# A change to a kernel

A Trainium2 kernel in raw Bass. Each change is traced through the code before it is run; then its result is given, and at the end why.

## The inputs

From the reference program:

~~~python
D_MODEL = 1024
BATCH = 1
SEQ = 512
DEPTH = 2
N_MIXERS = 2
N_RET = (DEPTH + 1) // 2
N_S5 = DEPTH // 2
RET_HEADS = 4
RET_DK = D_MODEL // RET_HEADS
RET_DV = 2 * RET_DK
RET_QK = RET_HEADS * RET_DK
RET_V = RET_HEADS * RET_DV
RET_PROJ = 2 * RET_QK + 2 * RET_V
RET_CHUNK = 128
ROPE_BASE = 10000.0
S5_GROUP = 16
S5_GROUPS = D_MODEL // S5_GROUP
S5_STATE = 64
DT_MIN = 1e-3
DT_MAX = 1e-1
D_FF = 2816
CONV_W = 3
EPS = 1e-6
GRID_W = 64
CTX_LEN = 256
N_FOURIER_GROUPS = 4
FOURIER_GROUP_DIM = D_MODEL // 8
FOURIER_WIDTH = N_FOURIER_GROUPS * FOURIER_GROUP_DIM
N_SGU_HEADS = 4
SGU_HEAD_DIM = D_MODEL // 8
SGU_WIDTH = N_SGU_HEADS * SGU_HEAD_DIM
CHUNK = 128
EVEN_IN_WIDTH = FOURIER_WIDTH + 2 * SGU_WIDTH
EVEN_OUT_WIDTH = FOURIER_WIDTH + SGU_WIDTH
NA_HEADS = 16
NA_HEAD_DIM = D_MODEL // NA_HEADS
WIN_H = 8
WIN_W = 16
N_MOD = 6
NEG_INF = -1e30
N_EVEN = (DEPTH + 1) // 2
N_ODD = DEPTH // 2
_drawn_inputs = setup_inputs
def setup_inputs(seed=0):
    out = dict(first_inputs(seed))
    for name, value in second_inputs(seed + 1).items():
        if name != "x":
            out[name + "_2"] = value
    return out
def setup_inputs(seed=0):
    import zlib
    import numpy as np
    out = dict(_drawn_inputs(seed))
    spreads = {}
    factors = {'s5_lam_re': 8.0,
     's5_c_im': 2.816,
     'ffn_conv_b': 5.138,
     'even_b_s_2': 3.402,
     'odd_q_g_2': 8.0,
     'odd_k_g_2': 8.0,
     'odd_rpb_2': 8.0,
     'ffn_conv_b_2': 8.0}
    for name, (base, spread) in spreads.items():
        noise = np.random.default_rng([zlib.crc32(name.encode()), seed]).standard_normal(out[name].shape)
        drawn = base * np.exp(spread * noise) if base else spread * noise
        out[name] = __import__('jax').numpy.asarray(drawn.astype(out[name].dtype))
    for name, factor in factors.items():
        out[name] = (out[name] * factor).astype(out[name].dtype)
    return out
~~~

## The kernel

This version passes the check below. Parts that the changes do not touch are left out, as marked.

~~~python
import math
from contextlib import ExitStack
import numpy as np
import concourse.bass as bass
from concourse import mybir
F = mybir.dt.float32
R = mybir.dt.float32r
B16 = mybir.dt.bfloat16
I32 = mybir.dt.int32
ALU = mybir.AluOpType
ACT = mybir.ActivationFunctionType
AX = mybir.AxisListType.X
P = 128
L = 512
LC = 256
NF = 22
# ... lines 17 to 30 left out
PLAN = []
for _u0, _n in [(0, 64), (64, 66), (130, 24), (154, 66), (220, 20), (220, 20), (240, 66), (240, 66),
                (306, 8), (314, 16), (314, 16), (330, 8), (338, 66)]:
    PLAN += range(_u0, _u0 + _n)
NR, NH, NA = 4, 3, 3
SETS = [[(0, 0)], [(1, 0)], [(2, 1), (4, 2)], [(3, 1), (5, 2)]]
LAYER_OF = [0, 1, 2, 3, 2, 3]
def ada_when(a):
    if a < 48:
        return 1 + (a - 16) * 3 // 2
    if a < 96:
        return 49 + (a - 48) * 3 // 2
# ... lines 43 to 51 stand in the diff
        return a // 48, i % 2, i // 2
    if i < 24:
# ... lines 54 to 62 left out
    def up(self, *names, by=1):
        self.n += by
        for name in names:
            self.at[name] = self.n
        return by
class Nothing:
    def then_inc(self, handle, by):
        return self
# ... lines 71 to 74 left out
        self.unit = -1
        self.pos = 8
        self.split = 0
# ... lines 78 to 80 left out
        self.side = []
    def wait_ge(self, signal, name):
        if self.e is not None:
            self.wait_own(signal, signal.at[name])
    def wait_own(self, signal, value):
        if self.e is not None and value > self.met.get(signal, 0):
            self.met[signal] = value
            self.e.wait_ge(signal.h, value)
    def matmul(self, out, lhsT, rhs, start, stop):
        return Nothing() if self.e is None else self.e.matmul(out, lhsT, rhs, start=start, stop=stop)
    def transpose(self, out, in_, identity):
        return Nothing() if self.e is None else self.e.transpose(out, in_, identity)
    def activation(self, out, in_, func, **k):
        return Nothing() if self.e is None else self.e.activation(out, in_, func, **k)
    def tensor_tensor(self, out, a, b, op):
        return Nothing() if self.e is None else self.e.tensor_tensor(out, a, b, op)
    def tensor_scalar(self, out, a, s0, s1, op0, op1=None):
# ... lines 98 to 100 left out
    def tensor_tensor_reduce(self, out, a, b, scale, start, op0, op1, total):
        return Nothing() if self.e is None else self.e.tensor_tensor_reduce(out, a, b, scale, start, op0, op1, total)
    def scalar_tensor_tensor(self, out, in0, scalar, in1, op0, op1):
        return Nothing() if self.e is None else self.e.scalar_tensor_tensor(out=out, in0=in0, scalar=scalar, in1=in1, op0=op0, op1=op1)
    def tensor_copy(self, out, in_):
        return Nothing() if self.e is None else self.e.tensor_copy(out, in_)
# ... lines 107 to 110 left out
    def reciprocal(self, out, in_):
        return Nothing() if self.e is None else self.e.reciprocal(out, in_)
    def memset(self, out, value):
        return Nothing() if self.e is None else self.e.memset(out, value)
    def dma_start(self, out, in_):
        return Nothing() if self.e is None else self.e.dma_start(out, in_)
    def step(self):
        self.ended += 1
        if self.beside is not None:
            self.beside(self)
        for g in list(self.side):
            if next(g, None) is None:
                self.side.remove(g)
# ... lines 124 to 128 left out
def build(nc, d):
    top = ExitStack()
    with top:
        n_tensors = [0]
        def sb(stack, name, shape, dt=F):
            n_tensors[0] += 1
            return stack.enter_context(nc.sbuf_tensor(f"{name}_{n_tensors[0]}", shape, dt))
        signals = []
        def sig(name):
            signals.append(Signal(top.enter_context(nc.semaphore(name))))
            return signals[-1]
        bk = [top.enter_context(nc.psum_tensor(f"bk{i}", [P, 512], F)) for i in range(8)]
        X = sb(top, "X", [P, 8, L])
        pv = sb(top, "pv", [P, NPV])
# ... lines 143 to 153 stand in the diff
        wk = [sb(top, "wk", [P, L]) for _ in range(5)]
        ssq = sb(top, "ssq", [P, L])
# ... lines 156 to 161 stand in the diff
            at, width = CC[name]
            return cst[:, at:at + width]
        def mod(ms, part, j):
            return mods[:, ms, 8 * part + j:8 * part + j + 1]
        class Mem:
            pass
        re, tb, f0, s5, f1, ev, ec, f2, c2, od, f3 = (Mem() for _ in range(11))
# ... lines 169 to 190 left out
            f0.gh, f0.gl = sb(sc, "gh", [P, HALF, L], R), sb(sc, "gl", [P, HALF, L], R)
        with ExitStack() as sc:
# ... lines 193 to 196 left out
            s5.T = sb(sc, "T", [P, 2, 2, 8, 64])
# ... lines 198 to 206 stand in the diff
            CX = sb(sc, "CX", [P, 8, LC])
            with ExitStack() as s2:
# ... lines 209 to 221 left out
                        m.gh, m.gl = sb(s3, "gh", [P, HALF, t], R), sb(s3, "gl", [P, HALF, t], R)
# ... lines 223 to 231 left out
                od.st = sb(s2, "st", [P, 8, 4])
        with ExitStack() as sc:
            f3.gh, f3.gl = sb(sc, "gh", [P, HALF, L], R), sb(sc, "gl", [P, HALF, L], R)
        tb.KT = [wk[4][0:16, :], ssq[0:16, :]]
        tb.lo, tb.hi = (t[:, :].rearrange("p (a q k) -> p a q k", a=2, k=8) for t in (wk[4], ssq))
# ... lines 237 to 243 left out
        od.ot = [cs[:, 1, 512 * n:512 * n + 512] for n in range(2)]
        od.MK = [wk[2][:, 0:256], wk[3][:, 0:384], wk[2][:, 256:512]]
# ... lines 246 to 264 stand in the diff
        act_wh, act_evac, act_half, act_step = sig("act_wh"), sig("act_evac"), sig("act_half"), sig("act_step")
        dve_wl, dve_evac, dve_half, dve_step = sig("dve_wl"), sig("dve_evac"), sig("dve_half"), sig("dve_step")
        dve_x, dve_mod = sig("dve_x"), sig("dve_mod")
        pool_step = sig("pool_step")
# ... lines 269 to 271 left out
        in_pos, in_bc, in_ctx = sig("in_pos"), sig("in_bc"), sig("in_ctx")
# ... lines 273 to 276 left out
        to_zero = sig("to_zero")
        in_EB, in_T = [sig(f"in_EB{i}") for i in range(6)], [sig(f"in_T{i}") for i in range(2)]
# ... lines 279 to 284 stand in the diff
        def ada_place(a):
            if a < 14:
                return first[a], in_first[a]
            return ar[(a - 14) % NA][:, :], in_ada[(a - 14) % NA]
        def columns(o, i):
            return o.rearrange("p (b r c) -> p b r c", b=4, c=16), i.rearrange("p (r b c) -> p b r c", b=4, c=16)
        def pe_claim(e, b, freed):
            if b in e.bank:
                e.wait_ge(*e.bank[b])
            e.bank[b] = freed
# ... lines 295 to 303 left out
        def pe_gemm(e, name, n_out, nk, xh, xl, ready, t, banks, freed, fresh=False, first=0):
# ... lines 305 to 378 left out
        def pe_norm_two(e):
# ... lines 380 to 384 left out
            for b, st, s in ((3, "fin", wk[1]), (6, "evx", wk[3])):
                e.wait_ge(act_step, ("sq", st, 7))
                e.matmul(bk[b][:, :], con("one1024"), s[:, :], False, True).then_inc(pe_norm.h, pe_norm.up((st, 7)))
        def pe_lead(e, st, names, freed):
# ... lines 389 to 399 stand in the diff
                            pe_norm_two(e)
                        else:
                            pe_norm_sum(e, st, L)
# ... lines 403 to 414 stand in the diff
                        i.then_inc(pe_side.h, pe_side.up(("lead", st, k)))
                e.step()
        def pe_halves(st):
            def ready(e, k):
                e.wait_ge(act_half, ("h", st, k))
                e.wait_ge(dve_half, ("h", st, k))
            return ready
        def pe_ret(e):
            ready = pe_halves("ret")
            xh, xl = lambda k: HH[:, k, :], lambda k: HL[:, k, :]
            th, tl = lambda k, tt: HH[:, k, tt * 128:tt * 128 + 128], lambda k, tt: HL[:, k, tt * 128:tt * 128 + 128]
            def project(h):
                for w in range(2):
                    pe_gemm(e, ("qk", h, w), 2, 8, xh, xl, ready, L, [2 * w, 2 * w + 1],
                            lambda m: (dve_step, ("rot", h, w, 4 + m)), fresh=(h == 0 and w == 0))
                pe_gemm_tok(e, ("v", h), 4, th, tl, ready, [0, 1, 2, 3], lambda tt: (act_evac, ("v", h, tt)))
                pe_gemm(e, ("g", h), 4, 8, xh, xl, ready, L, [0, 1, 2, 3], lambda m: (act_evac, ("g", h, m)))
# ... lines 432 to 521 left out
        def pe_s5(e):
            def project(u):
                pe_gemm(e, ("u", u), 2, 8, lambda k: HH[:, k, :], lambda k: HL[:, k, :], pe_halves("s5"), L, [2 * (u % 2), 2 * (u % 2) + 1],
                        lambda m: (act_evac, ("u", 2 * u + m)), fresh=(u == 1))
# ... lines 526 to 538 left out
            def outputs(qr):
# ... lines 540 to 542 left out
                for n in range(2):
                    e.wait_ge(in_EB[2 + n], ("M", 2 * qr + n))
                    for gg in range(8):
                        c1 = 256 * n + 64 * (gg // 2)
                        e.matmul(bk[banks[gg % 2]][:, c1:c1 + 64], s5.EB[:, 2 + n, gg * 128:gg * 128 + 128], s5.Ux[:, 16 * qr + 8 * n + gg, :], n == 0 and gg < 2, False)
                e.wait_ge(dve_step, ("z", qr))
                for n in range(2):
                    e.wait_ge(in_EB[4 + n], ("F", 2 * qr + n))
                    for q in range(4):
                        for ri in range(2):
                            for hf in range(2):
                                c0, c1, rows = (4 * ri + q) * 128, 256 * n + 64 * q, slice(64 * hf, 64 * hf + 64)
                                i = e.matmul(bk[banks[hf]][:, c1:c1 + 64], s5.EB[rows, 4 + n, c0:c0 + 128], s5.z[rows, qr % 2, ri, 4 * n + q, :], False, n + ri == 2 and q == 3)
                                if n + ri == 2 and q == 3:
# ... lines 557 to 567 stand in the diff
            outputs(2)
# ... lines 569 to 572 left out
        def pe_even(e, st, v, hh, hl, t):
            nt = t // 128
            xh, xl = lambda k: hh[:, k, :t], lambda k: hl[:, k, :t]
# ... lines 576 to 698 left out
        def pe_norm_late(e, st, t, units=0):
            for _ in range(units):
                yield True
            pe_norm_sum(e, st, t)
            yield True
        def pe_program(e):
# ... lines 705 to 710 left out
            e.side.append(tables)
            pe_ffn(e, "ffn0", f0, x_h, x_l, L)
# ... lines 713 to 719 stand in the diff
            e.side.append(pe_norm_late(e, "fc2", LC))
# ... lines 721 to 736 left out
        def act_split(e):
            u = e.split
            e.split += 1
            e.wait_ge(in_raw[u % NR], u)
# ... lines 741 to 746 stand in the diff
                m0 = first + 2
                for _ in range(2):
                    e.unit += 1
                    while e.split < min(e.unit + 2, len(PLAN)):
# ... lines 751 to 766 stand in the diff
        def act_cond(e, k):
            e.wait_ge(in_cond[k], "cond")
            e.activation(cs[:, k, :], cs[:, k, :], ACT.Silu).then_inc(act_step.h, act_step.up(("cond", k)))
        def act_square(e, st, src, j, t, after, direct=False):
            for w in after:
                e.wait_ge(*w)
            dst = norm_ring(st, t)[j % 2] if direct or j else ssq
            if direct and j >= 2:
                e.wait_ge(pe_norm, (st, j - 2))
            if not direct and j >= 3:
                e.wait_ge(pool_step, ("sq", st, j - 2))
            e.activation(dst[:, :t], src[:, j, :t], ACT.Square).then_inc(act_step.h, act_step.up(("sq", st, j)))
        def act_square_two(e, m):
            e.wait_ge(dve_x, ("ffn1", 1, m))
            for st, s, ring, gain in (("fin", ssq, wk[0:2], 1.0), ("evx", wk[4], wk[2:4], vec("fng", m))):
                if m >= 3:
                    e.wait_ge(pool_step, ("sq", st, m - 2))
                e.activation((ring[m % 2] if m else s)[:, :], X[:, m, :], ACT.Square, scale=gain).then_inc(act_step.h, act_step.up(("sq", st, m)))
        def act_lead(e, st, j):
            xh, _, ms, (shift, scale) = LEAD[st]
            if j == 0:
                wait_mod(e, LAYER_OF[ms], shift)
# ... lines 789 to 798 stand in the diff
            if st == "evx":
                e.wait_ge(dve_step, ("mean", st))
                e.activation(wk[4][:, :], wk[2][:, :], ACT.Sqrt).then_inc(act_step.h, act_step.up(("root", st)))
            else:
                act_root(e, st, L)
            act_adv(e, 1)
# ... lines 805 to 824 stand in the diff
        def act_norm(e, st, t, ms, parts, dh):
            act_root(e, st, t)
            if st != "ret":
                wait_mod(e, LAYER_OF[ms], parts[0])
# ... lines 829 to 914 left out
        def act_ffn(e, st, f, li, t, causal, nxt):
            for half in range(2):
                for jj in range(HALF):
                    j = half * HALF + jj
                    tm, pr = f.tm[j % 2][:, :t], f.pr[j % 2][:, :t]
                    def evac(m):
# ... lines 921 to 931 left out
                        if half:
# ... lines 933 to 941 stand in the diff
                    if nxt[0] in LEAD:
                        if st == "ffn0":
# ... lines 944 to 976 left out
        def act_s5(e):
            def evac(m):
                e.wait_ge(pe_main, ("u", m // 2, m % 2))
                if m >= 4:
                    e.wait_ge(to_U[m // 2 - 2], "u")
                e.activation(s5.uS[:, m % 4, :, :].rearrange("p s c -> p c s"), bk[m % 4][:, :].rearrange("p (c s) -> p c s", s=8), ACT.Copy
                             ).then_inc(act_evac.h, act_evac.up(("u", m)))
            def result(qr):
                for hf in range(2):
                    e.wait_ge(pe_side, ("F", qr, hf))
                    e.activation(s5.Yx[:, 16 * qr + hf:16 * qr + 16:2, :], bk[[6, 6, 0, 2][qr] + hf][:, :].rearrange("p (g c) -> p g c", c=64), ACT.Copy
                                 ).then_inc(act_evac.h, act_evac.up(("y", qr, hf)))
            def halve(qr):
                for m in (2 * qr, 2 * qr + 1):
                    e.wait_ge(in_Y[qr], "Yf")
# ... lines 992 to 1004 stand in the diff
            halve(1)
            result(3)
# ... lines 1007 to 1018 left out
        def act_even(e, st, v, hh, t, nxt, src):
            nt = t // 128
            def evac(m):
                e.wait_ge(pe_main, (st, "fu", m))
                dst, f = (v.fT[:, m, :], ACT.Copy) if m < 4 else (v.U[:, m - 4, :], ACT.Gelu_apprx_tanh)
                e.activation(dst, bk[m % 4][:, :t], f).then_inc(act_evac.h, act_evac.up((st, "fu", m)))
# ... lines 1025 to 1033 stand in the diff
            for tt in range(nt):
                e.wait_ge(pe_main, (st, "v", tt))
# ... lines 1036 to 1057 left out
        def act_odd(e):
# ... lines 1059 to 1067 left out
                    def evac(w):
                        i = i0 + m + w
                        e.wait_ge(pe_main, ("qkv", i0 + m, w))
                        if i >= 2:
                            e.wait_ge(dve_step, ("qk", i - 2))
                        b = (m + w) % 4
                        e.activation(qf[i % 2][:, :t], bk[b][:, :t], ACT.Copy).then_inc(act_step.h, act_step.up(("qf", i)))
                        e.activation(sq[i % 2][:, :t], bk[b][:, :t], ACT.Square).then_inc(act_step.h, act_step.up(("qsq", i)))
                        late.append((i, t))
                        if len(late) > 1:
                            finish()
# ... lines 1079 to 1126 left out
                if 0 <= i - 2 < 64:
                    turns(i - 2)
# ... lines 1129 to 1135 stand in the diff
                if j % 2:
                    yield True
            for _ in range(2):
                yield True
            yield from act_norm(e, "evc", LC, 4, (0, 1), CH)
# ... lines 1141 to 1190 left out
        def dve_split(e):
            u = e.split
            e.split += 1
            e.wait_ge(act_wh, u)
            e.tensor_tensor(wl[u % NH][:, :], raw[u % NR][:, :], wh[u % NH][:, :].bitcast(F), ALU.subtract).then_inc(dve_wl.h, dve_wl.up(u))
        def dve_gemm(e, n_out, nk, evac, fresh=False, first=0):
            m0 = first
            if fresh:
                m0 = first + 2
                for _ in range(2):
                    e.unit += 1
                    while e.split < min(e.unit + 2, len(PLAN)):
# ... lines 1203 to 1208 stand in the diff
                dve_adv(e, nk)
                evac(m)
        def dve_bias(e):
            for layer in range(4):
                for part in (1, 4):
                    b = vec(f"adab{layer}", 8 * part, 8)
                    if layer < 2:
                        e.tensor_scalar(b, b, 1.0, None, ALU.add).then_inc(dve_mod.h, dve_mod.up("bias"))
# ... lines 1217 to 1226 stand in the diff
                if dve_mod.n >= dve_mod.at.get("bias", 0) + 2:
# ... lines 1228 to 1234 stand in the diff
        def dve_rs(e, st, t):
# ... lines 1236 to 1265 stand in the diff
                e.wait_ge(pe_norm, ("fin", 7))
                e.wait_ge(pe_norm, ("evx", 7))
                e.tensor_scalar(wk[2][:, :], bk[3][:, :], EPS, EPS, ALU.add, ALU.mult).then_inc(dve_step.h, dve_step.up(("mean", "fin")))
                e.wait_ge(dve_step, ("mean", "fin"))
                e.tensor_tensor(wk[2][:, :], wk[2][:, :], bk[6][:, :], ALU.add).then_inc(dve_step.h, dve_step.up(("mean", "evx")))
# ... lines 1271 to 1274 left out
            for j in range(8):
                if j < 7:
                    scaled(j + 1)
                e.wait_ge(act_half, ("h", st, j))
                e.scalar_tensor_tensor(HL[:, j, :], wk[j % 4][:, :], mod(ms, shift, j), HH[:, j, :].bitcast(F), ALU.add, ALU.subtract
# ... lines 1280 to 1293 stand in the diff
                e.wait_ge(dve_step, ("rs", st))
                o, x, r = ring[j % 4], src[:, j, :t], wk[4][:, :t]
                if st == "ret":
                    e.wait_ge(dve_mod, (0, 1, j))
# ... lines 1298 to 1301 left out
                    e.tensor_scalar(o, o, mod(ms, parts[1], j), None, ALU.mult).then_inc(dve_step.h, dve_step.up(("sc", st, j)))
                    return
                e.scalar_tensor_tensor(o, x, mod(ms, parts[1], j), r, ALU.mult, ALU.mult).then_inc(dve_step.h, dve_step.up(("sc", st, j)))
# ... lines 1305 to 1327 left out
        def dve_add(e, name, src, X_, m, t, b, ms, part, before=None):
# ... lines 1329 to 1362 left out
                        def up(i):
                            return dve_step.h, dve_step.up(("rot", h, w, i))
# ... lines 1365 to 1425 left out
        def dve_ffn(e, st, f, li, ms, X_, t, causal, nxt=None):
            for half in range(2):
                for jj in range(HALF):
                    j = half * HALF + jj
                    tm, pr = f.tm[j % 2][:, :t], f.pr[j % 2][:, :t]
                    def evac(m):
# ... lines 1432 to 1446 left out
                        e.tensor_tensor(pr, tm, ps[:, :t], ALU.mult).then_inc(dve_evac.h, dve_evac.up((st, "up", j, 1)))
                        if half:
# ... lines 1449 to 1457 stand in the diff
                    wait_mod(e, 2, 1)
                    e.tensor_tensor(A8[:, 1, 0:8], mods[:, 2, 8:16], vec("fng", 0, 8), ALU.mult).then_inc(dve_step.h, dve_step.up(("gain", "evx")))
                    e.wait_ge(dve_step, ("gain", "evx"))
# ... lines 1461 to 1468 left out
            def up(*names):
                return dve_step.h, dve_step.up(*names)
# ... lines 1471 to 1570 left out
        def dve_s5(e):
            def states(qr):
# ... lines 1573 to 1575 left out
                def up(*names):
                    return dve_step.h, dve_step.up(*names)
# ... lines 1578 to 1601 left out
                if qr >= 2:
                    e.wait_ge(pe_side, ("F", qr - 2, 1))
                e.wait_ge(pool_step, "z0")
                e.wait_ge(dve_step, ("p", qr, 1))
                e.tensor_tensor(s5.z[:, qr % 2, 0, :, 1:64], x[0], x[1], ALU.subtract).then_inc(*up())
                e.wait_ge(dve_step, ("p", qr, 2))
                e.tensor_tensor(s5.z[:, qr % 2, 1, :, 1:64], x[2], x[3], ALU.add).then_inc(*up(("z", qr)))
# ... lines 1609 to 1618 stand in the diff
                low(qr)
            for m in range(8):
                def evac(w):
# ... lines 1622 to 1631 left out
                    e.tensor_tensor(xs, xs, s[:, :].rearrange("p (s c) -> p s c", s=8), ALU.add).then_inc(dve_x.h, dve_x.up(("s5", m)))
                    dve_end(e, "ffn1", m, 8)
                dve_gemm(e, 2, 8, evac, fresh=(m == 0))
        def dve_even(e, st, v, hh, hl, X_, t, ms):
            nt = t // 128
# ... lines 1637 to 1643 stand in the diff
                sqv = v.Ac[:, tt % 2, 0:2, :].rearrange("p a b -> p (a b)")
# ... lines 1645 to 1666 left out
        def dve_odd(e):
# ... lines 1668 to 1678 left out
                    def evac(w):
                        late.append((i0 + m + w, t, to, gain))
                        if len(late) > 1:
                            finish()
# ... lines 1683 to 1741 left out
            def add(m):
                dve_add(e, ("odd", m), ("odd", "out", m), X, m, L, m % 4, 3, 2)
# ... lines 1744 to 1750 stand in the diff
            e.beside = dve_beside
# ... lines 1752 to 1791 left out
        def pool_square_tile(e, st, to, ring, j, t):
            e.wait_ge(act_step, ("sq", st, j))
# ... lines 1794 to 1803 stand in the diff
                for j in range(1, 4):
# ... lines 1805 to 1816 left out
        def pool_tables(e):
            def up(*names):
                return pool_step.h, pool_step.up(*names)
# ... lines 1820 to 1840 left out
            own(1)
# ... lines 1842 to 1847 stand in the diff
                tr, ti = (T[:, 512 * n:512 * n + 512].rearrange("p (q a b) -> p q a b", a=8, b=8) for n in range(2))
# ... lines 1849 to 1886 left out
            for bt in range(8):
# ... lines 1888 to 1900 left out
                for ri in range(2):
                    e.wait_ge(act_step, ("E", bt, ri))
                    e.dma_start(E_d[bt, :, ri * 512:ri * 512 + 512], tb.stg[:, ri, :]).then_inc(to_E[ri].h, to_E[ri].up(bt, by=16))
                e.wait_ge(in_dd[bt % 2], bt)
                for hf in range(2):
                    K = tb.KT[hf].rearrange("p (g n) -> p g n", n=128)
                    e.wait_ge(act_step, ("K", bt, hf))
# ... lines 1908 to 1913 stand in the diff
                e.dma_start(M_d[16 * s:16 * s + 16, :, :], K_d[:, :, 112 - 16 * s:240 - 16 * s]).then_inc(to_M.h, to_M.up("M", by=16))
        def pool_s5(e):
            def load(n, src, name):
                e.dma_start(s5.EB[:, n, :], src).then_inc(in_EB[n].h, in_EB[n].up(name, by=16))
# ... lines 1918 to 2014 left out
        def pool_program(e):
# ... lines 2016 to 2021 left out
            pool_square(e, "ffn0", L)
            pool_tables(e)
# ... lines 2024 to 2029 stand in the diff
            e.wait_ge(dve_x, ("ffn1", 1, 7))
            e.dma_start(CX[:, :, :], d["ctx"]).then_inc(in_ctx.h, in_ctx.up("ctx", by=16))
# ... lines 2032 to 2034 left out
            e.wait_ge(pe_main, ("evx", "out", 7))
# ... lines 2036 to 2041 stand in the diff
        def sync_ada(e, a):
            to, s = ada_place(a)
            e.dma_start(to, d["ada"][a]).then_inc(s.h, s.up(a, by=16))
# ... lines 2045 to 2111 left out
def _weights(i):
# ... lines 2113 to 2126 left out
    gl = _fm(i["s5_w_glu"][0])
# ... lines 2128 to 2139 left out
    return np.ascontiguousarray(np.concatenate(out))
def _ada(i):
# ... lines 2142 to 2147 stand in the diff
    conv = lambda w: np.concatenate([_cols(w[k].reshape(-1)) for k in range(3)], axis=1)
    parts = {
# ... lines 2150 to 2158 left out
    return np.ascontiguousarray(np.concatenate([parts[n] for n in PV], axis=1))
# ... lines 2160 to 2177 left out
    st = np.clip(qc - 8, 0, 48)
# ... lines 2179 to 2187 left out
def _arrays(i):
    a = dict(_const())
    a["x"] = i["x"][0].T.reshape(8, 128, L).transpose(1, 0, 2)
    a["ctx"] = i["ctx_2"][0].T.reshape(8, 128, LC).transpose(1, 0, 2)
    a["pos"] = i["pos"][0]
# ... lines 2193 to 2198 stand in the diff
    a["ddiag"] = np.zeros((16, 64, 16), np.float32)
    a["ddiag"][np.arange(16), :, np.arange(16)] = i["s5_d"][0].reshape(64, 16).T
# ... lines 2201 to 2223 left out
~~~

## The check

Each version is built for the chip and then run in the instruction-level simulator with its race detector on. The run must end, and the outputs must be finite and agree with the reference within bounds. A version can fail by a data race, a semaphore race, a deadlock, NaN or inf, wrong values, a read of memory that it has not written, or a refusal by the build. The simulator fills memory that was never written with NaN and refuses most reads of bytes that still belong to an earlier tile.

## Change 1, to the kernel above

~~~diff
--- before.py
+++ after.py
@@ -43,9 +43,20 @@
     if a < 144:
         return 122 + (a - 96) * 15 // 8
     return 214 + (a - 144) * 3
+LEADS = {"ffn0": (0, (3, 4)), "s5": (1, (0, 1)), "ffn1": (1, (3, 4)), "evx": (2, (0, 1)), "ffn3": (3, (3, 4))}
+SEQ, WHEN = [], []
+for _a in range(192):
+    SEQ.append(_a)
+    WHEN.append(ada_when(_a))
+    for _st, _at in (("ffn0", 52), ("s5", 84), ("ffn1", 106), ("evx", 130), ("ffn3", 191)):
+        if _a == _at:
+            SEQ += [(_st, _n) for _n in range(3)]
+            WHEN += [ada_when(_a) + 1] * 3
+            WHEN[-3:] = [max(WHEN[-3:])] * 3
 ADA_AT = {}
-for _a in range(16, 192):
-    ADA_AT.setdefault(ada_when(_a), []).append(_a)
+for _p in range(16, len(SEQ)):
+    WHEN[_p] = max(WHEN[_p], WHEN[_p - 1])
+    ADA_AT.setdefault(WHEN[_p], []).append(_p)
 def ada_part(a):
     i = a % 48
     if i < 16:
@@ -143,11 +154,10 @@
         cst = sb(top, "cst", [P, NCC])
         mods = sb(top, "mods", [P, 6, 48])
         cs = sb(top, "cs", [P, 3, 1024])
-        HHx = sb(top, "HH", [P, 8, L + 2], R)
+        HH = sb(top, "HH", [P, 8, L], R)
         with ExitStack() as sc:
-            Yf = sb(sc, "Yf", [P, 8, L + 2])[:, :, 0:L]
-        HLx = sb(top, "HL", [P, 8, L + 2], R)
-        HH, HL = HHx[:, :, 0:L], HLx[:, :, 0:L]
+            Yf = sb(sc, "Yf", [P, 8, L])
+        HL = sb(top, "HL", [P, 8, L], R)
         raw = [sb(top, f"raw{i}", [P, 1024]) for i in range(NR)]
         wh = [sb(top, f"wh{i}", [P, 1024], R) for i in range(NH)]
         wl = [sb(top, f"wl{i}", [P, 1024], R) for i in range(NH)]
@@ -156,6 +166,7 @@
         ar = [sb(top, f"ar{i}", [P, 1024]) for i in range(NA)]
         rest = sb(top, "rest", [P, 2, 1024], B16)
         A8 = sb(top, "A8", [P, 3, 32])
+        led = sb(top, "led", [P, 32])
         def vec(name, i=0, n=1):
             return pv[:, PV[name][0] + i:PV[name][0] + i + n]
         def con(name):
@@ -198,9 +209,6 @@
             s5.rho = sb(sc, "rho", [P, 2, 8, 64])
             s5.v = sb(sc, "v", [P, 2, 8, 64])
             s5.z = sb(sc, "z", [P, 2, 2, 8, 64])
-        for m in (f1, f3):
-            with ExitStack() as sc:
-                m.xh, m.xl = sb(sc, "xh", [P, 8, L + 2], R), sb(sc, "xl", [P, 8, L + 2], R)
         with ExitStack() as sc:
             f1.gh, f1.gl = sb(sc, "gh", [P, HALF, L], R), sb(sc, "gl", [P, HALF, L], R)
         with ExitStack() as sc:
@@ -246,19 +254,20 @@
         od.Bh = [wk[n][:, 0:384] for n in range(2)]
         od.VAR = [(0, 256, 128), (256, 384, 0), (640, 256, 0)]
         E_d = nc.dram_tensor("E_d", (8, P, 1024), F, kind="Internal").ap()
+        S_d = nc.dram_tensor("S_d", (len(LEADS), 1024), F, kind="Internal").ap()
         F_d = nc.dram_tensor("F_d", (P, 8, 1024), F, kind="Internal").ap()
         K_d = nc.dram_tensor("K_d", (16, 64, 240), F, kind="Internal").ap()
         M_d = nc.dram_tensor("M_d", (P, 64, 128), F, kind="Internal").ap()
         T_d = nc.dram_tensor("T_d", (P, 4, 1024), F, kind="Internal").ap()
         U_d = nc.dram_tensor("U_d", (1024, 8, 64), F, kind="Internal").ap()
         Y_d = nc.dram_tensor("Y_d", (1024, 8, 64), F, kind="Internal").ap()
-        LEAD = {"ffn0": (HHx, HLx, 0, (3, 4)), "s5": (HHx, HLx, 1, (0, 1)), "ffn1": (f1.xh, f1.xl, 1, (3, 4)),
-                "evx": (HHx, HLx, 2, (0, 1)), "ffn3": (f3.xh, f3.xl, 3, (3, 4))}
+        LEAD = {st: ((f1.gh, f1.gl) if st == "ffn1" else (f3.gh, f3.gl) if st == "ffn3" else (HH, HL)) + LEADS[st] for st in LEADS}
         def lead_scale(st, j):
             _, _, ms, (_, part) = LEAD[st]
             return A8[:, 1, j:j + 1] if st == "evx" else mod(ms, part, j)
-        def lead_bank(m):
-            return bk[m][:, 0:256], bk[4 + m][:, 0:258]
+        def lead_shift(st, m):
+            n = 2 * list(LEADS).index(st) + m
+            return led[:, n:n + 1]
         def norm_ring(st, t):
             return [cs[:, 1, 256 * n:256 * n + 256] for n in range(4)] if st == "odc" else [w[:, :t] for w in wk[0:4]]
         pe_main, pe_norm, pe_side = sig("pe_main"), sig("pe_norm"), sig("pe_side")
@@ -279,6 +288,7 @@
         to_T, in_dd = [sig(f"to_T{i}") for i in range(2)], [sig(f"in_dd{i}") for i in range(2)]
         to_U, in_U = [sig(f"to_U{i}") for i in range(4)], [sig(f"in_U{i}") for i in range(4)]
         to_Y, in_Y = [sig(f"to_Y{i}") for i in range(4)], [sig(f"in_Y{i}") for i in range(4)]
+        to_S = sig("to_S")
         out_sem = sig("out_sem")
         def wait_mod(e, layer, part):
             e.wait_ge(dve_mod, (layer, part, 7))
@@ -389,11 +399,6 @@
             xh, xl = LEAD[st][0:2]
             for m in range(2):
                 pe_claim(e, m, freed(m))
-                pe_claim(e, 4 + m, (dve_step, ("fix", st, m)))
-            e.wait_ge(act_half, ("l", st, "shift"))
-            e.wait_ge(dve_half, ("l", st, "shift"))
-            for m in range(2):
-                left, right = lead_bank(m)
                 for k in range(8):
                     if m == 0 and k == 5:
                         if st == "evx":
@@ -403,12 +408,9 @@
                     h, lo = pe_enter(e)
                     e.wait_ge(act_half, ("l", st, k))
                     e.wait_ge(dve_half, ("l", st, k))
-                    e.matmul(left, h, xh[:, k, 0:256], k == 0, False)
-                    e.matmul(right, h, xh[:, k, 256:514], k == 0, False)
-                    e.matmul(left, h, xl[:, k, 0:256], False, False)
-                    e.matmul(right, h, xl[:, k, 256:514], False, False)
-                    e.matmul(left, lo, xh[:, k, 0:256], False, k == 7)
-                    i = e.matmul(right, lo, xh[:, k, 256:514], False, k == 7)
+                    e.matmul(bk[m][:, :], h, xh[:, k, :], k == 0, False)
+                    e.matmul(bk[m][:, :], h, xl[:, k, :], False, False)
+                    i = e.matmul(bk[m][:, :], lo, xh[:, k, :], False, k == 7)
                     if k == 7:
                         i.then_inc(pe_main.h, pe_main.up(names[m], ("unit", e.unit)))
                     elif m == 1:
@@ -557,11 +559,11 @@
                                     i.then_inc(pe_side.h, pe_side.up(("F", qr, hf)))
             pe_lead(e, "s5", [("u", 0, m) for m in range(2)], lambda m: (act_evac, ("u", m)))
             project(1)
+            project(2)
             states(0)
-            project(2)
+            project(3)
             states(1)
             outputs(0)
-            project(3)
             states(2)
             outputs(1)
             states(3)
@@ -713,7 +715,7 @@
             e.drain(tables)
             pe_s5(e)
             pe_ffn(e, "ffn1", f1, x_h, x_l, L)
-            e.side.append(pe_norm_late(e, "evc", LC, 6))
+            e.side.append(pe_norm_late(e, "evc", LC, 9))
             pe_even(e, "evx", ev, HH, HL, L)
             e.side.append(pe_norm_late(e, "fx2", L))
             pe_even(e, "evc", ec, CH, CL, LC)
@@ -741,6 +743,9 @@
             if u >= NH:
                 e.wait_ge(pe_main, ("unit", u - NH))
             e.activation(wh[u % NH][:, :], raw[u % NR][:, :], ACT.Copy).then_inc(act_wh.h, act_wh.up(u))
+        def act_ahead(e):
+            if e.split < min(e.unit + 3, len(PLAN)):
+                act_split(e)
         def act_gemm(e, n_out, nk, evac, fresh=False, first=0):
             m0 = first
             if fresh:
@@ -751,16 +756,25 @@
                         act_split(e)
                 e.step()
                 evac(first)
+                act_ahead(e)
                 evac(first + 1)
                 e.step()
             for m in range(m0, n_out):
                 act_adv(e, nk)
                 evac(m)
-        def act_ada_load(e, a):
-            if a < 192:
-                e.wait_ge(dve_mod, ("unit", a - NA))
-                to, s = ada_place(a)
-                e.dma_start(to, d["ada"][a]).then_inc(s.h, s.up(a, by=16))
+        def act_ada_load(e, p):
+            if p < len(SEQ):
+                e.wait_ge(dve_mod, ("unit", p - NA))
+                to, s = ada_place(p)
+                if SEQ[p] in range(192):
+                    src = d["ada"][SEQ[p]]
+                else:
+                    st, n = SEQ[p]
+                    i = list(LEADS).index(st)
+                    if n == 0:
+                        e.wait_ge(to_S, st)
+                    src = d["lead"][2 * i + n - 1] if n else S_d[i].partition_broadcast(P)
+                e.dma_start(to, src).then_inc(s.h, s.up(p, by=16))
         def act_beside(e):
             for a in ADA_AT.get(e.ended - 1, ()):
                 act_ada_load(e, a + NA)
@@ -789,10 +803,8 @@
                 wait_mod(e, LAYER_OF[ms], scale)
                 if st == "evx":
                     e.wait_ge(dve_step, ("gain", st))
-                e.activation(xh[:, :, L:L + 2], mods[:, ms, 8 * shift:8 * shift + 8].unsqueeze(2).to_broadcast([P, 8, 2]), ACT.Copy
-                             ).then_inc(act_half.h, act_half.up(("l", st, "shift")))
-            e.activation(xh[:, j, 0:L], X[:, j, :], ACT.Identity, scale=lead_scale(st, j)).then_inc(act_half.h, act_half.up(("l", st, j)))
-        def act_first(e, st, names):
+            e.activation(xh[:, j, :], X[:, j, :], ACT.Identity, scale=lead_scale(st, j)).then_inc(act_half.h, act_half.up(("l", st, j)))
+        def act_first(e, st, names, evac):
             xh, _, ms, (shift, _) = LEAD[st]
             act_adv(e, 1)
             e.pos = 8
@@ -805,20 +817,23 @@
             e.pos = 8
             for j in range(8):
                 e.wait_ge(dve_step, ("sc", st, j))
-                if xh is HHx:
+                if xh is HH:
                     e.wait_ge(*((pe_side, ("lead", st, j)) if j < 7 else (pe_main, names[1])))
                 e.activation(HH[:, j, :], wk[j % 4][:, :], ACT.Identity, bias=mod(ms, shift, j), scale=1.0).then_inc(act_half.h, act_half.up(("h", st, j)))
                 if j in (3, 4):
                     m = j - 3
                     e.wait_ge(dve_step, ("fix", st, m))
-                    e.activation(bk[m][:, :], bk[m][:, :], ACT.Identity, bias=A8[:, 2, 8 + m:9 + m], scale=1.0).then_inc(act_step.h, act_step.up(("fixed", st, m)))
+                    e.wait_ge(dve_mod, ("lead", st, m))
+                    e.activation(bk[m][:, :], bk[m][:, :], ACT.Identity, bias=lead_shift(st, m), scale=1.0).then_inc(act_step.h, act_step.up(("fixed", st, m)))
             if st == "evx":
                 e.wait_ge(pe_norm, ("fin", 7))
                 e.activation(ssq[:, :], bk[3][:, :], ACT.Sqrt, bias=con("eps"), scale=1.0).then_inc(act_step.h, act_step.up(("root", "fin")))
+            while e.split < min(e.unit + 4, len(PLAN)):
+                act_split(e)
             for m in range(2):
                 e.wait_ge(act_step, ("fixed", st, m))
-            e.step()
-            e.step()
+                evac(m)
+                e.step()
         def act_root(e, st, t):
             e.wait_ge(pe_norm, (st, 7))
             e.activation(wk[4][:, :t], bk[6][:, :t], ACT.Sqrt, bias=con("eps"), scale=1.0).then_inc(act_step.h, act_step.up(("root", st)))
@@ -933,9 +948,7 @@
                             after.append((pe_main, (st, "down", 0, 7)))
                         act_halve(e, ("g", st, half, jj), f.gh[:, jj, :], pr, after)
                     if st in LEAD and j == 0:
-                        act_first(e, st, [(st, "up", 0, m) for m in range(2)])
-                        evac(0)
-                        evac(1)
+                        act_first(e, st, [(st, "up", 0, m) for m in range(2)], evac)
                         continue
                     act_gemm(e, 2, 8, evac, fresh=(j == (st in LEAD)))
                 def last(m):
@@ -992,13 +1005,10 @@
                     e.activation(s5.Yf[:, m, :], s5.Yf[:, m, :], ACT.Gelu_apprx_tanh).then_inc(act_step.h, act_step.up(("gelu", m)))
                     act_halve(e, ("h", "glu", m), HH[:, m, :], s5.Yf[:, m, :], [(act_step, ("gelu", m))])
             e.wait_ge(to_F, 7)
-            act_first(e, "s5", [("u", 0, m) for m in range(2)])
-            evac(0)
-            evac(1)
+            act_first(e, "s5", [("u", 0, m) for m in range(2)], evac)
             for u in range(1, 4):
                 act_gemm(e, 2, 8, lambda m: evac(2 * u + m), fresh=(u == 1))
-                if u == 2:
-                    result(0)
+            result(0)
             result(1)
             halve(0)
             result(2)
@@ -1025,9 +1035,7 @@
             first = 0
             if st in LEAD:
                 first = 2
-                act_first(e, st, [(st, "fu", m) for m in range(2)])
-                evac(0)
-                evac(1)
+                act_first(e, st, [(st, "fu", m) for m in range(2)], evac)
             act_gemm(e, 8, 8, evac, fresh=True, first=first)
             for _ in range(4):
                 act_adv(e, 8)
@@ -1129,7 +1137,7 @@
             turn(turned.pop(0))
             act_gemm(e, 8, 8, lambda m: act_end(e, "ffn3", m, ("odd", m)))
         def act_norm_ctx(e):
-            for _ in range(2):
+            for _ in range(5):
                 yield True
             for j in range(8):
                 act_square(e, "evc", CX, j, LC, [(in_ctx, "ctx"), (dve_x, ("fin", 7))])
@@ -1203,6 +1211,8 @@
                         dve_split(e)
                 e.step()
                 evac(first)
+                if e.split < min(e.unit + 3, len(PLAN)):
+                    dve_split(e)
                 evac(first + 1)
                 e.step()
             for m in range(m0, n_out):
@@ -1217,10 +1227,14 @@
                     else:
                         gain = vec(("n1g" if part == 1 else "n2g") + str(layer - 2), 0, 8)
                         e.scalar_tensor_tensor(b, b, 1.0, gain, ALU.add, ALU.mult).then_inc(dve_mod.h, dve_mod.up("bias"))
-        def dve_ada_unit(e, a):
+        def dve_ada_unit(e, p):
+            if SEQ[p] not in range(192):
+                dve_lead_unit(e, p, *SEQ[p])
+                return
+            a = SEQ[p]
             layer, part, j = ada_part(a)
-            r, s = ada_place(a)
-            e.wait_ge(s, a)
+            r, s = ada_place(p)
+            e.wait_ge(s, p)
             e.wait_ge(dve_mod, "bias")
             for ms, ci in SETS[layer]:
                 e.wait_ge(act_step, ("cond", ci))
@@ -1228,7 +1242,17 @@
                     e.wait_own(dve_mod, dve_mod.n - 1)
                 gain = vec(("n1g" if part == 1 else "n2g") + str(layer - 2), j) if layer >= 2 and part in (1, 4) else 1.0
                 e.tensor_tensor_reduce(rest[:, dve_mod.n % 2, :], r, cs[:, ci, :], gain, vec(f"adab{layer}", 8 * part + j),
-                                       ALU.mult, ALU.add, mod(ms, part, j)).then_inc(dve_mod.h, dve_mod.up(("unit", a), (layer, part, j)))
+                                       ALU.mult, ALU.add, mod(ms, part, j)).then_inc(dve_mod.h, dve_mod.up(("unit", p), (layer, part, j)))
+        def dve_lead_unit(e, p, st, n):
+            if n == 0:
+                return
+            row, s0 = ada_place(p - n)
+            r, s = ada_place(p)
+            e.wait_ge(s0, p - n)
+            e.wait_ge(s, p)
+            e.wait_own(dve_mod, dve_mod.n - 1)
+            e.tensor_tensor_reduce(rest[:, dve_mod.n % 2, :], r, row, 1.0, 0.0, ALU.mult, ALU.add, lead_shift(st, n - 1)
+                                   ).then_inc(dve_mod.h, dve_mod.up(("unit", p), ("unit", p - n), ("lead", st, n - 1)))
         def dve_beside(e):
             for a in ADA_AT.get(e.ended, ()):
                 dve_ada_unit(e, a)
@@ -1236,30 +1260,23 @@
             e.wait_ge(act_step, ("root", st))
             e.reciprocal(wk[4][:, :t], wk[4][:, :t]).then_inc(dve_step.h, dve_step.up(("rs", st)))
         def dve_lead(e, st, j):
-            xh, xl, ms, (shift, _) = LEAD[st]
-            if j == 0:
-                e.wait_ge(act_half, ("l", st, "shift"))
-                e.tensor_tensor(xl[:, :, L:L + 2], mods[:, ms, 8 * shift:8 * shift + 8].unsqueeze(2).to_broadcast([P, 8, 2]), xh[:, :, L:L + 2].bitcast(F), ALU.subtract
-                                ).then_inc(dve_half.h, dve_half.up(("l", st, "shift")))
+            xh, xl = LEAD[st][0:2]
             e.wait_ge(act_half, ("l", st, j))
-            e.scalar_tensor_tensor(xl[:, j, 0:L], X[:, j, :], lead_scale(st, j), xh[:, j, 0:L].bitcast(F), ALU.mult, ALU.subtract
+            e.scalar_tensor_tensor(xl[:, j, :], X[:, j, :], lead_scale(st, j), xh[:, j, :].bitcast(F), ALU.mult, ALU.subtract
                                    ).then_inc(dve_half.h, dve_half.up(("l", st, j)))
         def dve_end(e, st, m, n):
             if m:
                 dve_lead(e, st, m - 1)
             if m == n - 1:
                 dve_lead(e, st, m)
-        def dve_first(e, st, names):
+        def dve_first(e, st, names, evac):
             _, _, ms, (shift, _) = LEAD[st]
             def scaled(j):
                 e.wait_ge(dve_step, ("rs", st))
                 e.scalar_tensor_tensor(wk[j % 4][:, :], X[:, j, :], lead_scale(st, j), wk[4][:, :], ALU.mult, ALU.mult).then_inc(dve_step.h, dve_step.up(("sc", st, j)))
             def complete(m):
-                left, right = lead_bank(m)
                 e.wait_ge(pe_main, names[m])
-                e.tensor_copy(A8[:, 2, 8 + m:9 + m], right[:, 256:257]).then_inc(dve_step.h, dve_step.up())
-                e.tensor_tensor(bk[m][:, 0:256], left, wk[4][:, 0:256], ALU.mult).then_inc(dve_step.h, dve_step.up())
-                e.tensor_tensor(bk[m][:, 256:512], right[:, 0:256], wk[4][:, 256:512], ALU.mult).then_inc(dve_step.h, dve_step.up(("fix", st, m)))
+                e.tensor_tensor(bk[m][:, :], bk[m][:, :], wk[4][:, :], ALU.mult).then_inc(dve_step.h, dve_step.up(("fix", st, m)))
             dve_adv(e, 1)
             e.pos = 8
             if st == "evx":
@@ -1280,14 +1297,21 @@
                                        ).then_inc(dve_half.h, dve_half.up(("h", st, j)))
                 if j in (2, 3):
                     complete(j - 2)
-            if st == "evx":
-                e.wait_ge(act_step, ("root", "fin"))
-                e.reciprocal(ssq[:, :], ssq[:, :]).then_inc(dve_step.h, dve_step.up(("rs", "fin")))
-                e.wait_ge(dve_step, ("rs", "fin"))
-                for j in range(8):
-                    e.scalar_tensor_tensor(X[:, j, :], X[:, j, :], vec("fng", j), ssq[:, :], ALU.mult, ALU.mult).then_inc(dve_x.h, dve_x.up(("fin", j)))
-            e.step()
-            e.step()
+            while e.split < min(e.unit + 4, len(PLAN)):
+                dve_split(e)
+            for m in range(2):
+                evac(m)
+                e.step()
+        def dve_final(e):
+            for _ in range(3):
+                yield True
+            e.wait_ge(act_step, ("root", "fin"))
+            e.reciprocal(ssq[:, :], ssq[:, :]).then_inc(dve_step.h, dve_step.up(("rs", "fin")))
+            e.wait_ge(dve_step, ("rs", "fin"))
+            for j in range(8):
+                if j % 3 == 0:
+                    yield True
+                e.scalar_tensor_tensor(X[:, j, :], X[:, j, :], vec("fng", j), ssq[:, :], ALU.mult, ALU.mult).then_inc(dve_x.h, dve_x.up(("fin", j)))
         def dve_norm(e, st, src, t, ms, parts, dh, dl, view=None):
             ring = norm_ring(st, t)
             def scaled(j):
@@ -1449,9 +1473,7 @@
                             e.wait_ge(pe_main, (st, "down", 0, 7))
                         dve_low(e, ("g", st, half, jj), f.gl[:, jj, :], pr, f.gh[:, jj, :])
                     if st in LEAD and j == 0:
-                        dve_first(e, st, [(st, "up", 0, m) for m in range(2)])
-                        evac(0)
-                        evac(1)
+                        dve_first(e, st, [(st, "up", 0, m) for m in range(2)], evac)
                         continue
                     dve_gemm(e, 2, 8, evac, fresh=(j == (st in LEAD)))
                 if half and nxt == "evx":
@@ -1609,10 +1631,12 @@
             def low(qr):
                 for m in (2 * qr, 2 * qr + 1):
                     dve_low(e, ("h", "glu", m), HL[:, m, :], s5.Yf[:, m, :], HH[:, m, :])
-            dve_first(e, "s5", [("u", 0, m) for m in range(2)])
+            dve_first(e, "s5", [("u", 0, m) for m in range(2)], lambda m: None)
             for u in range(1, 4):
                 dve_gemm(e, 2, 8, lambda m: None, fresh=(u == 1))
-                states(u - 1)
+                if u >= 2:
+                    states(u - 2)
+            states(2)
             low(0)
             states(3)
             for qr in range(1, 4):
@@ -1637,7 +1661,8 @@
             first = 0
             if st in LEAD:
                 first = 2
-                dve_first(e, st, [(st, "fu", m) for m in range(2)])
+                e.side.append(dve_final(e))
+                dve_first(e, st, [(st, "fu", m) for m in range(2)], lambda m: None)
             dve_gemm(e, 8, 8, lambda m: None, fresh=True, first=first)
             dve_adv(e, 32)
             for tt in range(nt):
@@ -1744,7 +1769,7 @@
                 dve_end(e, "ffn3", m, 8)
             dve_gemm(e, 8, 8, add)
         def dve_norm_ctx(e):
-            for _ in range(8):
+            for _ in range(11):
                 yield True
             yield from dve_norm(e, "evc", CX, LC, 4, (0, 1), CH, CL)
         def dve_program(e):
@@ -1794,10 +1819,16 @@
             if j > 1:
                 e.wait_ge(pool_step, ("sq", st, j - 1))
             e.tensor_tensor(to[:, :t], to[:, :t], ring[j % 2][:, :t], ALU.add).then_inc(pool_step.h, pool_step.up(("sq", st, j)))
+        def pool_shift(e, st):
+            ms, (part, _) = LEADS[st]
+            wait_mod(e, LAYER_OF[ms], part)
+            e.dma_start(S_d[list(LEADS).index(st)].rearrange("(p j) -> p j", j=8), mods[:, ms, 8 * part:8 * part + 8]).then_inc(to_S.h, to_S.up(st, by=16))
         def pool_decay(e, h):
             e.dma_start(re.D[:, h % 2, :], d["decay"][:, h, :]).then_inc(in_decay[h % 2].h, in_decay[h % 2].up(h, by=16))
         def pool_ret(e):
             for h in range(3):
+                if h == 2:
+                    pool_shift(e, "ffn0")
                 if h < 2:
                     e.wait_ge(dve_evac, ("sc", h, 3))
                     pool_decay(e, h + 2)
@@ -1842,6 +1873,7 @@
             e.tensor_tensor(br, br, u0, ALU.subtract).then_inc(*up())
             own(1)
             e.tensor_tensor(bi, bi, u1, ALU.add).then_inc(*up())
+            pool_shift(e, "s5")
             e.wait_ge(dve_step, ("tb", "turns"))
             for qr in range(4):
                 T = (tb.ET[:, :, :, :, :].rearrange("p a q k i -> p (a q k i)"), tb.CA[:, :, :, :, :].rearrange("p a q k i -> p (a q k i)"))[qr % 2]
@@ -1908,6 +1940,7 @@
                     e.tensor_tensor(K[:, :, 0:16], K[:, :, 0:16], tb.dd[:, bt % 2, hf::2, :], ALU.add).then_inc(*up())
                     own()
                     e.dma_start(K_d[:, 8 * bt + hf:8 * bt + 8:2, 112:240], K).then_inc(to_K[hf].h, to_K[hf].up(bt, by=16))
+            pool_shift(e, "ffn1")
             e.wait_ge(to_K[0], 7)
             e.wait_ge(to_K[1], 7)
             for s in range(8):
@@ -2024,6 +2057,7 @@
             pool_square(e, "s5", L)
             pool_s5(e)
             pool_square(e, "ffn1", L)
+            pool_shift(e, "evx")
             for j in range(1, 7):
                 pool_square_tile(e, "fin", ssq, wk[0:2], j, L)
                 pool_square_tile(e, "evx", wk[4], wk[2:4], j, L)
@@ -2036,6 +2070,7 @@
             pool_even_tables(e, ec, LC, in_even[1])
             pool_square(e, "fc2", LC)
             pool_square(e, "odd", L)
+            pool_shift(e, "ffn3")
             pool_square(e, "odc", LC)
             pool_odd(e)
             pool_square(e, "ffn3", L)
@@ -2142,6 +2177,10 @@
     ws = [i["ada_w"][0], i["ada_w"][1], i["ada_w_2"][0], i["ada_w_2"][1]]
     return np.ascontiguousarray(np.concatenate(
         [w.T.reshape(48, 128, 1024)[[8 * p + j for _, p, j in map(ada_part, range(48))]] for w in ws]))
+def _lead(i):
+    n = NF * 128
+    pairs = [(i["ffn_w_up"][0], n, 0), (i["s5_w_in"][0], 0, 128), (i["ffn_w_up"][1], n, 0), (i["even_w_in_2"][0], 0, 128), (i["ffn_w_up_2"][1], 0, n)]
+    return np.stack([w[:, c:c + 128].T.reshape(128, 8, 128).transpose(0, 2, 1).reshape(128, 1024) for w, c0, c1 in pairs for c in (c0, c1)])
 def _pv(i):
     dup = lambda v: np.concatenate([v, v]).reshape(128, 1)
     pair = lambda v: v.reshape(32, 128).T
@@ -2193,6 +2232,7 @@
     a["pv"] = _pv(i)
     a["wts"] = _weights(i)
     a["ada"] = _ada(i)
+    a["lead"] = _lead(i)
     a["cond"] = np.stack([i["c"][0], i["c_2"][0], i["c_ctx_2"]])
     a["wsT"] = i["even_w_s_2"][0].transpose(2, 0, 1)
     a["bs"] = i["even_b_s_2"]
~~~

### Trace

1. Hunks in order.
- Top: `LEADS`; `SEQ` and `WHEN` add three entries per lead stage; `ADA_AT` now lists positions.
- Buffers: `HH`, `HL`, `Yf` shrink to L columns; new `led` [128,32]; `f1.xh/xl` and `f3.xh/xl` vanish; new DRAM `S_d` (5,1024).
- `LEAD` maps ffn1 and ffn3 to their `gh`/`gl`; `lead_shift` indexes `led`; new semaphore `to_S`.
- `pe_lead`: banks 4 and 5 dropped, one 512-column group in bank m.
- `pe_s5`: projections 2 and 3 move earlier. The evc norm on PE goes from 6 to 9 yields.
- ACT: `act_ahead`, positional loads, `act_first` takes `evac`, `result(0)` moves after u=3, `act_norm_ctx` goes from 2 to 5 yields.
- DVE: `dve_lead_unit`, one-piece `complete`, `dve_final` as a side generator, `dve_s5` reordered, `dve_norm_ctx` goes from 8 to 11 yields.
- Pool: `pool_shift` at five places. Host: `_lead`.

2. Does the shift vector match its weight rows? `pool_shift` writes `mods[p, 8*part+j]` to DRAM index 8p+j. `_lead` takes 128 columns, transposes to (out, k, p), then `.transpose(0, 2, 1)` gives index 8p+k. Both agree. The partition of `led` is the output channel, as the ACT bias needs. Ten columns of 32 are used.

3. Are the ring slots safe? Stage ffn0 has `_at` 52, so positions 53, 54, 55 hold n=0,1,2, and WHEN is 56 for all three. With NA=3 they fill three different slots. The n=2 unit does `up(("unit", p), ("unit", p - n), ...)`, re-marking the row's position 53 at its own count. Load 56 waits `("unit", 53)`, thus after both readers. ACT issues it at ended 57, DVE's unit runs at ended 56. The order holds. Both reductions wait the row's and their own DMA count.

4. Are the shifts ready when the row loads?
- s5: row at 88, WHEN[85] is 100, so ACT loads at 101; shift (1,0,7) is a=62, at step 70.
- evx: row at 140, loaded at 183; shift is a=110, at step 148.
- ffn3: row at 204, loaded at 350; layer 3 starts at a=144 and its part order is partly hidden, but a=182 would give 328.
- ffn1: row at 113, loaded at 138, after layer 1 ends at a=95.
The row load waits `to_S`, which follows `wait_mod`. Whether Pool's wait holds up table work that ACT needs rests on omitted lines.

5. Is `led` written before ACT reads it? DVE runs the reductions at 56, 104, 141, 186 and 356. The evx lead starts at 220, and ACT waits `(dve_mod, ("lead", st, m))`. `rest` is protected by `wait_own(dve_mod, dve_mod.n - 1)`.

6. `pe_lead`: bank m gets start at k=0 and stop at `k == 7`, 512 fp32, exactly one bank. DVE waits `names[m]`, multiplies in place, ACT waits `("fix", st, m)`. In-place PSUM with one PSUM and one SBUF input is legal. The Trainium skill forbids two engines in one bank and quadrant at once; these three are serialized by the waits.

7. Can the first `f1.gh[:, 0, :]` write hit PE's lead read? ACT passes `("fixed", st, 1)` before `evac(1)`, which follows `names[1]`, PE's last lead read. For m=0 the omitted body decides, although only the pair's product is halved. Overlap of bytes 32896 to 45056 with s5 or odd buffers cannot be formed from the printed allocations.

8. s5 order. PE: project 1, 2, states 0, project 3, states 1, outputs 0. ACT's evac for m=6 waits `to_U[1]`, which PE's states(1) already needed earlier. DVE's states(2) waits F of 0, which PE issues in outputs(0), before states(2). Banks 0–3 go through claims. No cycle among printed lines.

9. Now the deferred final scale. `dve_final` is appended before `dve_first`, whose two steps are calls 1 and 2. Calls 1, 2, 3 yield. Call 4 does the reciprocal and yields at j=0. Call 5 does j=0,1,2. Call 6 does j=3,4,5. Call 7 does j=6,7. So `("fin", 7)` is issued in DVE's call 7.

10. Who waits for it? `act_norm_ctx`: five yields, then call 6 runs `act_square(e, "evc", CX, 0, ...)` with `(dve_x, ("fin", 7))` among its waits. The append line is left out, but the counts fit one common start: ACT squares in calls 6–9, PE sums in call 10, DVE normalizes in call 12 together with ACT's root. Thus ACT stops at the end of its step 6 until DVE's step 7.

11. Can DVE get from step 6 to step 7 alone? Its `evac` is `lambda m: None`, so only splits matter, and `dve_split` does `e.wait_ge(act_wh, u)`. Relative units: both engines leave `*_first` at unit 1 with split raised to 5. The fresh pair goes to unit 3, the ahead split makes it 6, steps 3 and 4 pass. Then m=4 is unit 4 and step 5, m=5 is unit 5 and step 6, m=6 is unit 6 and step 7. With the unit+3 lookahead that both fresh paths establish, units 6, 7 and 8 are split in those three advances. With unit+2 a split still falls in unit 6's advance.

12. ACT has split through unit 7 when it stops. DVE, in the advance before step 7, waits `act_wh` of unit 8, which ACT performs only in its own advance for m=6, behind the blocked square. DVE therefore never reaches call 7. The bodies of `act_adv` and `dve_adv` are omitted; only an ACT lookahead one unit deeper than DVE's would break the cycle, and the printed `unit + 3` and `unit + 4` limits are equal on both.

13. Before the change, `("fin", j)` was issued inside `dve_first`, ahead of both steps, and ACT asked for it at call 3. So the wait was behind, whereas now it points one step ahead. PE cannot relieve it, since it produces neither `wh` nor `fin`.

14. Weighing. The data path of the shift, the ring and the PSUM groups hold on printed lines. The cycle ACT square → `("fin", 7)` → DVE split → `act_wh` → ACT is independent of timing. It rests on equal lookahead and a common append point, both indicated but not printed. Possible overlaps of `gh`/`gl` are weaker suspicions. The forecast is a hang in the evx stage.

Verdict before the run: it deadlocks (chance of passing: 36 in 100).

### Result

The version deadlocked.

~~~text
DeadlockException: Deadlock detected!
simulate(): machine quiescent with 6 timeline(s) still parked — deadlock:
  Core 0: ACT waits for DVE, DVE waits for ACT.
  Core 0: ACT is stuck at I-7801 (Activation, kernel.py:105): dve_evac (Sem108) is 45 and must be >= 46. DVE I-2944 (TensorTensor, kernel.py:107) would add 1, but comes 4 instructions after I-2940, where DVE is stuck; 386 more instructions would add to it.
  Core 0: DVE is stuck at I-2940 (EventSemaphore, just before kernel.py:113): in_ada2 (Sem120) is 400 and must be >= 416. ACT I-7806 (DMACopy, kernel.py:127) would add 16, but comes 3 instructions after I-7801, where ACT is stuck; 38 more instructions would add to it.
  Core 0: PL is stuck at I-11269 (DMACopy, kernel.py:127): act_step (Sem106) is 70 and must be >= 71. ACT I-7813 (Activation, kernel.py:105) would add 1, but comes 8 instructions after I-7801, where ACT is stuck; 258 more instructions would add to it.
  Core 0: SP is stuck at I-399 (EventSemaphore, just before kernel.py:127): act_wh (Sem103) is 107 and must be >= 108. ACT I-7804 (Activation, kernel.py:105) would add 1, but comes 2 instructions after I-7801, where ACT is stuck; 398 more instructions would add to it.
  Core 0: PE is stuck at I-15151 (EventSemaphore, just before kernel.py:101): act_step (Sem106) is 70 and must be >= 71. ACT I-7813 (Activation, kernel.py:105) would add 1, but comes 8 instructions after I-7801, where ACT is stuck; 258 more instructions would add to it.
~~~

## Trying a fix

DVE needs `in_ada2` at 416, the 26th load of that slot: position 91. The s5 entries 88 to 90 get 103 + 1 = 104, and `ada_when(85)` is also 104, so DVE asks for four positions of a three-slot ring at step 104. ACT issues load 91 at step 105, but first waits for `dve_evac` 46, behind DVE's stall. `WHEN[_p] = max(WHEN[_p], WHEN[_p - 1])` permits this; position 56 has the same slip. A repair can keep positions NA apart in different steps; the schedule line covers every stage. The same backward order likely recurs in evx: ACT's call 6 wants `("fin", 7)`, which `dve_final` gives in call 7; one yield fewer gives it in call 6.

~~~diff
--- before.py
+++ after.py
@@ -56,5 +56,5 @@
 ADA_AT = {}
 for _p in range(16, len(SEQ)):
-    WHEN[_p] = max(WHEN[_p], WHEN[_p - 1])
+    WHEN[_p] = max(WHEN[_p], WHEN[_p - 1], WHEN[_p - NA] + 1)
     ADA_AT.setdefault(WHEN[_p], []).append(_p)
 def ada_part(a):
@@ -1304,5 +1304,5 @@
                 e.step()
         def dve_final(e):
-            for _ in range(3):
+            for _ in range(2):
                 yield True
             e.wait_ge(act_step, ("root", "fin"))
~~~

Position 91 moves to step 105 and 56 to 57, no earlier than the ACT step that loads them, while each row and its two weight tiles stay in one step. Position 90 already had a load in its own step and passed. The final scale then meets the context squares in the same step. Left over are the memory shared by `f1.gh` or `f3.gh` with buffers of neighbouring stages, and left-out advance bodies. These later stages never ran, so a hidden fault is quite possible. Chance of passing: 66 in 100.

The patched version failed with a data race.

~~~text
RaceCondition: Single-core race (core 0)
WRITE(wk_20) without proper synchronization with prior op READ(wk_20) which is Pool instruction #408, but this WRITE is only synchronized with Pool instructions through #407.
Prior Instruction I-11614 :  PL TensorTensor wait:S[act_step]>=146 out=[dt.float32@ssq_24_set:[[512, 128], [1, 512]]] in=[dt.float32@ssq_24_set:[[512, 128], [1, 512]], dt.float32@wk_20_set:[[512, 128], [1, 512]]] op=AluOpType.add  update:S[pool_step]++1
[cut]
~~~

### A second try, on top of the first

The first fault is gone: `in_ada2` no longer blocks; one it hid now shows. Pool #408 adds `wk[1]` (`wk_20`) into `ssq` over 512 columns; a WRITE to `wk_20` is ordered only behind #407. The writer's line is cut. Likely the read is an "fx2" square: evx's output units are steps 232 to 239, and its squares use `ssq` and `wk[1]`. The evc normalization, a side generator writing the same `wk` tiles, started in DVE's call 9, step 228; `range(11)` starts it at 231, so its later calls reach those squares. A repair must restore the old start: 2, 6 and 8 yields. ACT then wants `("fin", 7)` in call 3, so `dve_final` must end by then: reciprocal in call 1, four scalings each in calls 2 and 3.

~~~diff
--- before.py
+++ after.py
@@ -716,5 +716,5 @@
             pe_s5(e)
             pe_ffn(e, "ffn1", f1, x_h, x_l, L)
-            e.side.append(pe_norm_late(e, "evc", LC, 9))
+            e.side.append(pe_norm_late(e, "evc", LC, 6))
             pe_even(e, "evx", ev, HH, HL, L)
             e.side.append(pe_norm_late(e, "fx2", L))
@@ -1138,5 +1138,5 @@
             act_gemm(e, 8, 8, lambda m: act_end(e, "ffn3", m, ("odd", m)))
         def act_norm_ctx(e):
-            for _ in range(5):
+            for _ in range(2):
                 yield True
             for j in range(8):
@@ -1304,11 +1304,9 @@
                 e.step()
         def dve_final(e):
-            for _ in range(2):
-                yield True
             e.wait_ge(act_step, ("root", "fin"))
             e.reciprocal(ssq[:, :], ssq[:, :]).then_inc(dve_step.h, dve_step.up(("rs", "fin")))
             e.wait_ge(dve_step, ("rs", "fin"))
             for j in range(8):
-                if j % 3 == 0:
+                if j % 4 == 0:
                     yield True
                 e.scalar_tensor_tensor(X[:, j, :], X[:, j, :], vec("fng", j), ssq[:, :], ALU.mult, ALU.mult).then_inc(dve_x.h, dve_x.up(("fin", j)))
@@ -1770,5 +1768,5 @@
             dve_gemm(e, 8, 8, add)
         def dve_norm_ctx(e):
-            for _ in range(11):
+            for _ in range(8):
                 yield True
             yield from dve_norm(e, "evc", CX, LC, 4, (0, 1), CH, CL)
~~~

The evc normalization returns to the step counts of the passing version, clear of the "fx2" squares, and the last four scalings of the final scale are still deferred out of `dve_first`. ACT's call 3 meets DVE's call 3 in the same step, and DVE needs no later ACT split to get there. The writer is inferred, since the message is cut, so the race could belong to another stage; later stages, with the ffn3 lead in `f3.gh`, have not yet run. Chance of passing: 66 in 100.

The patched version passed the check.

The run confirms that both reported faults are gone; the patched version was not run on a chip. The try guessed the writer, the left-out generator bodies and the common start, and its hunks were not tested apart. "A repair must restore the old start" is too strong: a smaller delay was not ruled out. The patch cures the race but gives up the three-call delay of the evc normalization and part of the deferral of the final scale.

## Why change 1 failed

The deciding rule comes from `act_beside` and `dve_beside`: a load issued in a later step than its use deadlocks where ACT, before it issues that load, needs something that DVE does only after the use. Keeping `WHEN[p]` at or above `WHEN[p - NA] + 1` rules this late issue out; position 56 broke that bound too, and the run still got past it. Before the change, units three apart stood at least 4 steps apart, so each load was issued at least 3 steps ahead. A chip would hang too, because the two queues wait on semaphores in a cycle.

The second fault has its own rule. A side generator that writes shared tiles must be done with them ahead of the increment that the next stage's squares wait for, unless another wait orders the two. The yield counts likely kept the evc normalization clear of those squares before the change.

The trace in hindsight. The outcome was reached by a wrong cause. Step 10 settled on `("fin", 7)` in evx; the run stopped earlier, at position 91 by the s5 lead entries.

Step 3 is false: "ACT issues it at ended 57, DVE's unit runs at ended 56. The order holds." Those numbers are right but show the load one step late. At ffn0 ACT likely needed nothing from DVE in between. Step 14 repeats the error where it says that the ring holds on printed lines.

Step 8 is false: "PE's states(1) already needed earlier". The new order puts `project(3)` before `states(1)`.

Steps 11 and 12 rest on the omitted `act_adv` and `dve_adv`. No run tested their cycle: the first try already moved the final scale one call earlier. On the common start that step 10 assumes, the patched version ends the scale in call 3, where ACT asks for it. Step 10 has the three-call delay, but the trace does not follow it to the later writes of `wk`, where the second fault likely lay. Step 7's doubt about overlapping buffers produced no failure in the passing run.

To carry over. When entries are inserted into a schedule whose loads one engine issues a ring depth ahead and another consumes, compute the issue step and the use step of the first entry after each insertion. A load issued in a later step than its use deadlocks if the issuing engine needs the consumer in between. When a side generator is delayed, compute its last call too, and compare it with the next use of the tiles that it writes.
